# A change to a kernel

A Trainium2 kernel in Tile. Each change is traced through the code before it is run; then its result is given, and at the end why.

## The inputs

From the reference program:

~~~python
D_MODEL = 1024
BATCH = 1
SEQ = 512
DEPTH = 2
SB_HEADS = 4
SB_HEAD_DIM = 128
SB_WIDTH = SB_HEADS * SB_HEAD_DIM
SB_BLOCK = 128
SSM_D_INNER = 3 * D_MODEL // 2
SSM_HEAD_DIM = 64
SSM_HEADS = SSM_D_INNER // SSM_HEAD_DIM
SSM_GROUPS = 8
SSM_STATE = 128
SSM_CONV = 4
SSM_CHUNK = 128
SSM_CONV_DIM = SSM_D_INNER + 2 * SSM_GROUPS * SSM_STATE
FFN_HIDDEN = 2816
NORM_EPS = 1e-6
DT_MIN = 1e-3
DT_MAX = 1e-1
IN_WIDTH = 3 * SB_WIDTH + SSM_D_INNER + SSM_CONV_DIM + SSM_HEADS + 2 * D_MODEL
IN_SPLITS = (
    SB_WIDTH,
    2 * SB_WIDTH,
    3 * SB_WIDTH,
    3 * SB_WIDTH + SSM_D_INNER,
    3 * SB_WIDTH + SSM_D_INNER + SSM_CONV_DIM,
    3 * SB_WIDTH + SSM_D_INNER + SSM_CONV_DIM + SSM_HEADS,
    3 * SB_WIDTH + SSM_D_INNER + SSM_CONV_DIM + SSM_HEADS + D_MODEL,
)
kernel_name = "hybrid_stickbreaking_mamba2_macaron"
_drawn_inputs = setup_inputs
def setup_inputs(seed: int = 0) -> dict:
    key = jax.random.key(seed)
    ks = jax.random.split(key, 24)
    def dense(k, shape, fan_in):
        return jax.random.normal(k, shape, jnp.float32) * (fan_in ** -0.5)
    def gain(k, width):
        return 1.0 + 0.02 * jax.random.normal(k, (DEPTH, width), jnp.float32)
    dt = jnp.exp(jax.random.uniform(ks[8], (DEPTH, SSM_HEADS), jnp.float32,
                                    minval=math.log(DT_MIN), maxval=math.log(DT_MAX)))
    dt_bias = dt + jnp.log(-jnp.expm1(-dt))
    a_log = jnp.log(jax.random.uniform(ks[9], (DEPTH, SSM_HEADS), jnp.float32, minval=1.0, maxval=16.0))
    return {
        "x": jax.random.normal(ks[0], (BATCH, SEQ, D_MODEL), jnp.float32),
        "ffn1_norm": gain(ks[1], D_MODEL),
        "ffn1_w_up": dense(ks[2], (DEPTH, D_MODEL, 2 * FFN_HIDDEN), D_MODEL),
        "ffn1_w_down": dense(ks[3], (DEPTH, FFN_HIDDEN, D_MODEL), FFN_HIDDEN),
        "mix_norm": gain(ks[4], D_MODEL),
        "w_in": dense(ks[5], (DEPTH, D_MODEL, IN_WIDTH), D_MODEL),
        "conv_w": dense(ks[6], (DEPTH, SSM_CONV, SSM_CONV_DIM), SSM_CONV),
        "conv_b": 0.02 * jax.random.normal(ks[7], (DEPTH, SSM_CONV_DIM), jnp.float32),
        "dt_bias": dt_bias,
        "a_log": a_log,
        "d_skip": 1.0 + 0.02 * jax.random.normal(ks[10], (DEPTH, SSM_HEADS), jnp.float32),
        "ssm_norm": gain(ks[11], SSM_D_INNER),
        "w_branch_sb": dense(ks[12], (DEPTH, SB_WIDTH, D_MODEL), SB_WIDTH),
        "w_branch_ssm": dense(ks[13], (DEPTH, SSM_D_INNER, D_MODEL), SSM_D_INNER),
        "w_out": dense(ks[14], (DEPTH, D_MODEL, D_MODEL), D_MODEL),
        "ffn2_norm": gain(ks[15], D_MODEL),
        "ffn2_w_up": dense(ks[16], (DEPTH, D_MODEL, 2 * FFN_HIDDEN), D_MODEL),
        "ffn2_w_down": dense(ks[17], (DEPTH, FFN_HIDDEN, D_MODEL), FFN_HIDDEN),
        "final_norm": 1.0 + 0.02 * jax.random.normal(ks[18], (D_MODEL,), jnp.float32),
    }
def setup_inputs(seed=0):
    import zlib
    import numpy as np
    out = dict(_drawn_inputs(seed))
    spreads = {}
    factors = {'ffn1_norm': 4.034,
     'conv_b': 2.958,
     'd_skip': 7.104,
     'ssm_norm': 4.299,
     'ffn2_norm': 5.583,
     'final_norm': 2.906}
    for name, (base, spread) in spreads.items():
        noise = np.random.default_rng([zlib.crc32(name.encode()), seed]).standard_normal(out[name].shape)
        drawn = base * np.exp(spread * noise) if base else spread * noise
        out[name] = __import__('jax').numpy.asarray(drawn.astype(out[name].dtype))
    for name, factor in factors.items():
        out[name] = (out[name] * factor).astype(out[name].dtype)
    return out
~~~

## The kernel

This version passes the check below. Parts that the changes do not touch are left out, as marked.

~~~python
from contextlib import ExitStack
import concourse.bass as bass
import concourse.tile as tile
from concourse import mybir
from concourse.masks import make_identity
F32 = mybir.dt.float32
F32R = mybir.dt.float32r
I32 = mybir.dt.int32
AF = mybir.ActivationFunctionType
ALU = mybir.AluOpType
PSUM = bass.MemoryType.PSUM
DRAM = bass.MemoryType.DRAM
ENGINES = {mybir.EngineType.PE, mybir.EngineType.Activation, mybir.EngineType.DVE, mybir.EngineType.Pool}
P = 128
SEQ = 512
NT = SEQ // P
DM = 1024
KB = DM // P
DEPTH = 2
SBH = 4
SBW = SBH * P
DIN = 1536
GROUPS = 8
HPG = 3
HD = 64
GW = HPG * HD
HEADS = GROUPS * HPG
FFN = 2816
FB = FFN // P
SLICES = ((0, 8), (8, 16), (16, 22))
EPS = 1e-6
KCONV = 4
OFF_Q, OFF_K, OFF_V = 0, SBW, 2 * SBW
OFF_Z = 3 * SBW
OFF_X = OFF_Z + DIN
OFF_B = OFF_X + DIN
OFF_C = OFF_B + GROUPS * P
OFF_DT = OFF_C + GROUPS * P
OFF_GS = OFF_DT + HEADS
OFF_GM = OFF_GS + DM
G_FFN1, G_MIX, G_FFN2, G_FIN = 0, 8, 16, 24
G_SSM = 32
G_DTB = 44
G_ALOG = G_DTB + 1
G_D = G_ALOG + 1
NPAR = G_D + HEADS
GROUP_ORDER = (3, 4, 0, 1, 2)
EARLY = 6
GATE_AT = {1: "gs", 3: "gm"}
MERGE_ORDER = tuple(range(EARLY, KB)) + tuple(range(EARLY))
NCONV = GROUPS * 4 * (KCONV + 1)
def group_cols(g):
    x0, z0 = OFF_X + g * GW, OFF_Z + g * GW
    b0, c0 = OFF_B + g * P, OFF_C + g * P
    return (list(range(x0, x0 + GW)) + list(range(z0, z0 + GW))
            + list(range(b0, b0 + P)) + list(range(c0, c0 + P)))
def ssm_rows():
    rows = []
    for p in range(GROUPS // 2):
        a, b = 2 * p * GW, (2 * p + 1) * GW
        rows += list(range(a, a + P)) + list(range(b, b + P))
        rows += list(range(a + P, a + GW)) + list(range(b + P, b + GW))
    return rows
def qkv_order():
    yield from (("q", 0), ("k", 0), ("q", 1), ("k", 1), ("v", 0), ("v", 1))
    for h in range(2, SBH):
        yield from (("q", h), ("k", h), ("v", h))
        if h == SBH - 2:
            yield "dt", None
def unit_order(layer):
    def ffn(f):
        for s, (j0, j1) in enumerate(SLICES):
            for j in range(j0, j1):
                yield (layer, f, "gate", j), KB
                yield (layer, f, "up", j), KB
            for m in range(KB):
                yield (layer, f, "down", s, m), j1 - j0
# ... lines 78 to 80 left out
    for g in range(GROUPS):
        for i, c in enumerate(GROUP_ORDER):
            yield (layer, "grp", g, c), KB
            if g < EARLY and i in GATE_AT:
                yield (layer, GATE_AT[i], g), KB
    for m in range(EARLY, KB):
        yield (layer, "gs", m), KB
        yield (layer, "gm", m), KB
    for m in MERGE_ORDER[:2]:
        yield (layer, "bsb", m), SBH
    for i, m in enumerate(MERGE_ORDER):
        yield (layer, "bssm", m, 0), 6
        yield (layer, "bssm", m, 1), 6
# ... lines 94 to 98 left out
def all_units():
    table, off = {}, 0
    for layer in range(DEPTH):
        for key, n in unit_order(layer):
            table[key] = (off, n)
            off += n * P * P
    return table, off
class Builder:
    LOOK = 2
    AHEAD = 4
    PITCH = 5
    ROOM = 3
    SPARE = 2
    def __init__(self, ctx, tc, xT, wflat, par, taps, out):
        self.tc, self.nc = tc, tc.nc
        self.ctx = ctx
        self.xT, self.wflat, self.par, self.taps, self.out = xT, wflat, par, taps, out
        self.units, _ = all_units()
        self.keys = list(self.units)
        self.pos = 0
        self.raw, self.loaded = [], []
        self.count = 0
        self.side = []
        self.xd = None
    def name(self, s):
        self.count += 1
        return f"{s}_{self.count}"
    def t(self, pool, shape, tag, dtype=F32, bufs=None):
        return pool.tile(list(shape), dtype, tag=tag, name=self.name(tag), bufs=bufs)
    def spawn(self, gen, wait=0):
        self.side.append([gen, wait])
    def tick(self):
        for task in list(self.side):
            task[1] -= 1
            if task[1] <= 0:
                try:
                    task[1] = next(task[0])
                except StopIteration:
                    self.side.remove(task)
    def flush(self):
        while self.side:
            self.tick()
    def take(self, tag):
        while not self.room[tag]:
            yield 1
        self.room[tag] -= 1
        return self.t(self.mp, [P, SEQ], tag, bufs=self.ROOM)
    def give(self, *tags):
        for tag in tags:
            self.room[tag] += 1
    def fetch(self, i):
        off, n = self.units[self.keys[i]]
        raw = self.t(self.wraw, [P, KB * P], "wraw")
        self.nc.sync.dma_start(raw[:, :n * P], self.wflat[off:off + n * P * P].rearrange("(p f) -> p f", p=P))
        self.raw.append(raw)
    def convert(self, i):
        nc = self.nc
        key = self.keys[i]
        n = self.units[key][1] * P
        raw, self.raw[i] = self.raw[i], None
        hi = self.t(self.wsp, [P, KB * P], "whi", F32R)
        lo = self.t(self.wsp, [P, KB * P], "wlo", F32R)
        nc.scalar.copy(hi[:, :n], raw[:, :n])
        yield 2
        nc.vector.tensor_tensor(lo[:, :n], raw[:, :n], hi[:, :n].bitcast(F32), op=ALU.subtract)
        self.loaded[i] = (hi, lo)
    def ahead(self):
        last = len(self.keys) - 1
        while len(self.loaded) <= min(self.pos + self.LOOK, last):
            i = len(self.loaded)
            while len(self.raw) <= i:
                self.fetch(len(self.raw))
            self.loaded.append(None)
            self.spawn(self.convert(i))
        while len(self.raw) <= min(self.pos + self.AHEAD, last) and len(self.raw) - len(self.loaded) < 2:
            self.fetch(len(self.raw))
    def unit(self, *key):
        assert self.keys[self.pos] == key, (self.keys[self.pos], key)
        self.ahead()
        w = self.loaded[self.pos]
        assert w is not None, key
        self.loaded[self.pos] = None
        self.pos += 1
        return w
    def mm3(self, ps, a, b, start, stop, **kw):
        mm = self.nc.tensor.matmul
        mm(ps, a[0], b[0], start=start, stop=False, **kw)
        mm(ps, a[1], b[0], start=False, stop=False, **kw)
        mm(ps, a[0], b[1], start=False, stop=stop, **kw)
    def dense(self, ps, w, rhs, k0, k1, start=True, stop=True, each=None):
        for k in range(k0, k1):
            ks = slice((k - k0) * P, (k - k0 + 1) * P)
            self.mm3(ps, (w[0][:, ks], w[1][:, ks]), rhs[k], start and k == k0, stop and k == k1 - 1)
            if each is not None:
                next(each, None)
            self.tick()
    def product(self, rhs, *key):
        ps = self.t(self.pmm, [P, SEQ], "mm")
        self.dense(ps, self.unit(*key), rhs, 0, self.units[key][1])
        return ps
    def project(self, *key, swap=False, aside=False):
        ps = self.t(self.pa, [P, SEQ], "pa") if aside else self.t(self.pmm, [P, SEQ], "mm")
        w, normed = self.unit(*key), self.normed
        if swap and not normed and self.scaled_blocks >= KB // 2:
            new = []
            each = self.swapped(new)
            for _ in range(len(self.hx)):
                next(each)
            self.dense(ps, w, self.h, 0, KB, each=each)
            self.h, self.normed = new, True
        else:
            self.dense(ps, w, self.h, 0, KB)
        return ps, normed
    def swapped(self, new):
        nc = self.nc
        for k in range(KB):
            hi, lo = self.hx[k] if k < len(self.hx) else self.pair(self.hp, ("hhi", "hlo"))
            new.append((hi, lo))
            nc.scalar.copy(hi, self.tt[k])
            nc.vector.tensor_tensor(lo, self.tt[k], hi.bitcast(F32), op=ALU.subtract)
            yield
    def scale_blocks(self, gain):
        while self.rs is None:
            yield 1
        for k in range(KB):
            self.nc.vector.scalar_tensor_tensor(self.tt[k], self.x[k], gain[:, k:k + 1], self.rs,
                                                op0=ALU.mult, op1=ALU.mult)
            self.scaled_blocks = k + 1
            yield 1
    def open_norm(self, tiles, gain):
        self.tt, self.normed, self.scaled_blocks = tiles, False, 0
        self.spawn(self.scale_blocks(gain))
    def split(self, parts, src, scale=None):
        hi, lo = parts
        if scale is None:
            self.nc.scalar.copy(hi, src)
        else:
            self.nc.scalar.activation(hi, src, AF.Copy, scale=scale)
        yield 1
        if scale is None:
            self.nc.vector.tensor_tensor(lo, src, hi.bitcast(F32), op=ALU.subtract)
        else:
            self.nc.vector.scalar_tensor_tensor(lo, src, scale, hi.bitcast(F32), op0=ALU.mult, op1=ALU.subtract)
    def pair(self, pool, tags, shape=(P, SEQ)):
        return tuple(self.t(pool, shape, tag, F32R) for tag in tags)
    def opening_loads(self):
        nc, n = self.nc, KB * P // 2
        self.raw = [self.t(self.wraw, [P, KB * P], "wraw") for _ in range(2)]
        for half in range(2):
            hs = slice(half * n, half * n + n)
            for i, raw in enumerate(self.raw):
                off, _ = self.units[self.keys[i]]
                src = self.wflat[off:off + KB * P * P].rearrange("(p f) -> p f", p=P)
                nc.scalar.dma_start(raw[:, hs], src[:, hs])
        for m in range(KB):
            nc.sync.dma_start(self.x[m], self.xT[m])
    def opening(self, gain):
        nc, n = self.nc, 2 * P
        raws, w = self.raw, []
        self.raw, self.loaded = [None, None], [None, None]
        for _ in raws:
            w.append((self.t(self.wsp, [P, KB * P], "whi", F32R), self.t(self.wsp, [P, KB * P], "wlo", F32R)))
        ps = [self.t(self.pmm, [P, SEQ], "mm") for _ in raws]
        for k in range(KB):
            for i, (raw, (hi, lo)) in enumerate(zip(raws, w)):
                if k % 2 == 0:
                    cs = slice(k * P, k * P + n)
                    nc.scalar.copy(hi[:, cs], raw[:, cs])
                    nc.vector.tensor_tensor(lo[:, cs], raw[:, cs], hi[:, cs].bitcast(F32), op=ALU.subtract)
                if i == 0:
                    for _ in self.norm_split(k, gain):
                        pass
            ks, h = slice(k * P, k * P + P), self.h[k]
            for a, b in ((0, 0), (1, 0), (0, 1)):
                for p, parts in zip(ps, w):
                    nc.tensor.matmul(p, parts[a][:, ks], h[b], start=k + a + b == 0, stop=k == KB - 1 and b == 1)
            if k >= KB - 3 and k % 2:
                self.pos = k // 2 - 2
                self.ahead()
            self.tick()
            self.tick()
        self.pos = 2
        return ps
    def consts(self):
        nc = self.nc
        c = self.cst
        self.ident = c.tile([P, P], F32, name="ident")
        make_identity(nc, self.ident)
        self.ones = c.tile([P, P], F32, name="ones")
        nc.vector.memset(self.ones, 1.0)
        self.eps = c.tile([P, 1], F32, name="eps")
        nc.vector.memset(self.eps, EPS)
        self.nones = c.tile([P, P], F32R, name="nones")
        self.ntri = c.tile([P, P], F32R, name="ntri")
        with self.tc.tile_pool(name="cst_tmp", bufs=1, reuse_waits="tile") as tp:
            neg = tp.tile([P, P], F32, name="neg")
            nc.vector.memset(neg, -1.0)
            nc.vector.tensor_copy(self.nones, neg)
            tri = tp.tile([P, P], F32, name="tri")
            nc.gpsimd.affine_select(out=tri, in_=neg, pattern=[[-1, P]], compare_op=ALU.is_ge, fill=0.0,
                                    base=0, channel_multiplier=1)
            nc.vector.tensor_copy(self.ntri, tri)
    def rsqrt_small(self, v, y):
        eng = self.nc.vector
        t = self.t(self.mp, v.shape, "gnt", bufs=1)
        eng.tensor_scalar(y.bitcast(I32), v.bitcast(I32), -0.5, 1597463007.0, op0=ALU.mult, op1=ALU.add)
        for _ in range(3):
            eng.scalar_tensor_tensor(t, y, -0.5, v, op0=ALU.mult, op1=ALU.mult)
            eng.tensor_tensor(t, t, y, op=ALU.mult)
            eng.scalar_tensor_tensor(y, t, 1.5, y, op0=ALU.add, op1=ALU.mult)
    def norm_start(self):
        self.h = []
        self.rs = None
    def norm_split(self, m, gain):
        nc, x = self.nc, self.x[m]
        hi, lo = self.pair(self.hp, ("hhi", "hlo"))
        nc.scalar.activation(hi, x, AF.Copy, scale=gain[:, m:m + 1])
        yield 1
        nc.vector.scalar_tensor_tensor(lo, x, gain[:, m:m + 1], hi.bitcast(F32), op0=ALU.mult, op1=ALU.subtract)
        self.h.append((hi, lo))
    def norm_square(self, m, last=False):
        nc, x = self.nc, self.x[m]
        if m == 0:
            self.acc = self.t(self.nrm, [P, SEQ], "acc")
            nc.scalar.activation(self.acc, x, AF.Square)
            return
        sq = self.t(self.nrm, [P, SEQ], "sq")
        nc.scalar.activation(sq, x, AF.Square)
        self.parts = [self.acc]
        if last and m == KB - 1:
            self.parts.append(sq)
            return
        yield 1
        eng = nc.gpsimd if self.pos > 2 and m < KB - 1 else nc.vector
        eng.tensor_tensor(self.acc, self.acc, sq, op=ALU.add)
    def norm_end(self, wait):
        nc = self.nc
        yield wait
        ps = self.t(self.ptr, [P, SEQ], "pt")
        for part in self.parts:
            nc.tensor.matmul(ps, self.ones, part, start=part is self.parts[0], stop=part is self.parts[-1])
        yield 3
        y, t = self.t(self.nrm, [P, SEQ], "rs"), self.t(self.nrm, [P, SEQ], "acc")
        v = self.t(self.nrm, [P, SEQ], "sq")
        nc.scalar.activation(y, ps, AF.Ln, scale=1.0 / DM, bias=self.eps)
        nc.scalar.activation(y, y, AF.Exp, scale=-0.5)
        nc.vector.tensor_scalar(v, ps, 1.0 / DM, EPS, op0=ALU.mult, op1=ALU.add)
        yield 2
        nc.vector.tensor_tensor(t, y, v, op=ALU.mult)
        nc.vector.scalar_tensor_tensor(t, t, -0.5, y, op0=ALU.mult, op1=ALU.mult)
        nc.vector.scalar_tensor_tensor(y, t, 1.5, y, op0=ALU.add, op1=ALU.mult)
        self.rs = y
    def scaled(self, r, ps, scale=None):
        nc = self.nc
        while self.rs is None:
            yield 1
        if scale is None:
            nc.vector.tensor_tensor(r, ps, self.rs, op=ALU.mult)
        else:
            nc.vector.scalar_tensor_tensor(r, ps, scale, self.rs, op0=ALU.mult, op1=ALU.mult)
    def gate(self, pg, g, normed):
        nc = self.nc
        if normed:
            nc.scalar.activation(g, pg, AF.Silu)
        else:
            yield from self.scaled(g, pg)
            yield 3
            nc.scalar.activation(g, g, AF.Silu)
            yield 1
            nc.gpsimd.tensor_tensor(g, g, self.rs, op=ALU.mult)
        self.gated[g.name] = True
        yield 1
    def up(self, pu, g, fp, ap, act):
        while not self.gated.pop(g.name, False):
            yield 1
        a = self.t(fp, [P, SEQ], "a")
        self.nc.vector.tensor_tensor(a, pu, g, op=ALU.mult)
        yield 1
        parts = self.pair(ap, ("act", "act"))
        yield from self.split(parts, a)
        act.append(parts)
    def down(self, pd, m, gain, last):
        x = self.x[m]
        self.nc.vector.scalar_tensor_tensor(x, pd, 0.5, x, op0=ALU.mult, op1=ALU.add)
        if last:
            yield from self.x_final(m, gain)
    def x_final(self, m, gain):
        x = self.x[m]
        yield 1
        if gain is not None:
            yield from self.norm_split(m, gain)
        else:
            self.xg.append(self.t(self.fin, [P, SEQ], "xg", bufs=KB))
        if m == 0:
            self.nc.scalar.preload_act_table_set("natural_log_exp_and_others")
        yield from self.norm_square(m, gain is None)
        if gain is None:
            self.nc.scalar.activation(self.xg[m], x, AF.Copy, scale=self.pars[0][:, G_FIN + m:G_FIN + m + 1])
        if self.xd is not None:
            self.nc.sync.dma_start(self.xd[m], x)
        if m == KB - 1:
            yield from self.norm_end(3)
    def ffn(self, layer, f, gain, gain_next):
        tc = self.tc
        with tc.tile_pool(name=f"act{layer}{f}", bufs=18, reuse_waits="tile") as ap, \
                tc.tile_pool(name=f"ffn{layer}{f}", bufs=3, reuse_waits="tile") as fp, \
                tc.tile_pool(name=f"hx{layer}{f}", bufs=self.SPARE, reuse_waits="tile") as hx, \
                tc.tile_pool(name=f"tt{layer}{f}", bufs=KB, reuse_waits="tile") as tp:
            self.hx = [self.pair(hx, ("xhi", "xlo")) for _ in range(self.SPARE)]
            self.gated = {}
            self.open_norm([self.t(tp, [P, SEQ], "tt") for _ in range(KB)], gain)
            for s, (j0, j1) in enumerate(SLICES):
                act = []
                last = s == len(SLICES) - 1
                for j in range(j0, j1):
                    g = self.t(fp, [P, SEQ], "g")
                    if self.pos == 0:
                        (pg, pu), normed = self.opening(gain), False
                        self.spawn(self.gate(pg, g, normed))
                    else:
                        pg, normed = self.project(layer, f, "gate", j)
                        self.spawn(self.gate(pg, g, normed))
                        pu, _ = self.project(layer, f, "up", j, swap=True)
                    self.spawn(self.up(pu, g, fp, ap, act))
                for m in range(KB):
                    ps = self.t(self.pmm, [P, SEQ], "mm")
                    self.dense(ps, self.unit(layer, f, "down", s, m), act, 0, j1 - j0)
                    if last and m == 0:
                        self.norm_start()
                        self.xd = self.t(self.dr, [KB, P, SEQ], "xd") if f == 1 else None
                    self.spawn(self.down(ps, m, gain_next, last))
    def dt_stage(self, layer, ps):
        nc, mp = self.nc, self.mp
        par = self.pars[layer]
        b = [slice(32 * i, 32 * i + 32) for i in range(4)]
        x = yield from self.take("raw")
        nc.vector.tensor_scalar(x, ps, par[:, G_DTB:G_DTB + 1], None, op0=ALU.add)
        restart = self.t(mp, [P, NT, P], "y", bufs=1)
        nc.gpsimd.memset(restart, 1.0)
        nc.gpsimd.memset(restart[:, :, 0:1], 0.0)
        yield 2
        u = yield from self.take("raw")
        nc.scalar.activation(u, x, AF.Abs)
        nc.scalar.activation(u, u, AF.Exp, scale=-1.0)
# ... lines 443 to 485 left out
        nc.vector.tensor_copy(self.tok, pt)
        self.give("raw", "raw", "cv", "cv")
        self.dt_done = True
    def transposed(self, src, n=NT):
        pt = self.t(self.ptr, [P, SEQ], "pt")
        for c in range(n):
            cs = slice(c * P, (c + 1) * P)
            self.nc.tensor.transpose(pt[:, cs], src[:, cs], self.ident)
        return pt[:, :n * P].rearrange("p (c d) -> p c d", d=P)
    def qkv_parts(self, t, ps, normed, parts):
        scale = P ** -0.5 if t == "q" else None
        if normed and t != "v":
            two = self.pair(self.yt, ("yt", "yt"))
            yield from self.split(two, ps, scale)
            parts[t] = two
            return
        r = yield from self.take("raw")
        if normed:
            self.nc.scalar.copy(r, ps)
# ... lines 505 to 513 left out
        yield from self.split(two, r)
        self.give("raw")
        parts[t] = two
    def causal(self, ap, op):
        self.nc.gpsimd.affine_select(out=ap, in_=ap, pattern=[[1, P]], compare_op=op, fill=0.0,
                                     base=0, channel_multiplier=-1)
    def attention(self, h, parts):
        nc, mp = self.nc, self.mp
        while self.attention_on or "k" not in parts:
            yield 1
        self.attention_on = True
        yield 1
        q, k = parts["q"], parts["k"]
        at = [sum(SEQ - i * P for i in range(j)) for j in range(NT + 1)]
        spt = [self.t(mp, [P, at[NT]], "xz", F32R) for _ in range(2)]
        pzs, sps, ws, bufs, ready = {}, {}, {}, {}, set()
        def scores(j):
            n = SEQ - j * P
            js, qs = slice(j * P, (j + 1) * P), slice(j * P, SEQ)
            while not self.scratch_free:
                yield 1
            slot = bufs[j] = self.scratch_free.pop(0)
            e = self.scratch[:, slot, :n]
            pz = pzs[j] = self.t(self.pa, [P, SEQ], "pa")
            self.mm3(pz[:, :n], (k[0][:, js], k[1][:, js]), (q[0][:, qs], q[1][:, qs]), True, True)
            yield 1 if n < 300 else 2
            nc.scalar.activation(e, pz[:, :n], AF.Abs)
            nc.scalar.activation(e, e, AF.Exp, scale=-1.0)
            nc.scalar.activation(e, e, AF.Ln, bias=1.0)
            yield 2 if n < 300 else 3
            nc.vector.scalar_tensor_tensor(e, pz[:, :n], 0.0, e, op0=ALU.max, op1=ALU.add)
            yield 1
            self.causal(e[:, :P], ALU.is_gt)
            yield 1
            yield from self.split([s[:, at[j]:at[j] + n] for s in spt], e)
            yield 2
            sps[j] = [s[:, at[j]:at[j] + n] for s in spt]
        def weights(j):
            n = SEQ - j * P
            while j not in sps:
                yield 1
            pz = pzs[j]
            for i in reversed(range(j, NT)):
                lhs = self.ntri if i == j else self.nones
                for part in sps[i]:
                    nc.tensor.matmul(pz[:, (i - j) * P:n], lhs, part, start=False,
                                     stop=(i == j and part is sps[i][1]), skip_group_check=True)
            yield 1 if n < 300 else 2
            w = self.scratch[:, bufs[j], :n]
            nc.scalar.activation(w, pz[:, :n], AF.Exp)
            yield 1
            self.causal(w[:, :P], ALU.is_gt)
            yield 1
            two = self.pair(mp, [("bT", "cT", "btok", "dec")[j]] * 2, (P, n))
            yield from self.split(two, w)
            self.scratch_free.append(bufs[j])
            ws[j] = two
        self.spawn(scores(3))
        yield 1
        self.spawn(scores(2))
        self.spawn(weights(3))
        self.spawn(weights(2))
        while 3 not in ws:
            yield 1
        self.spawn(scores(1))
        self.spawn(weights(1))
        while 2 not in ws:
            yield 1
        self.spawn(scores(0))
        self.spawn(weights(0))
        while 0 not in sps:
            yield 1
        yield 1
        self.attention_on = False
        while len(ws) < NT or "v" not in parts:
            yield 1
        yield 2
        v = parts["v"]
        po = self.t(self.ptr, [P, SEQ], "pt")
        for j in range(NT):
            self.mm3(po[:, j * P:], (v[0][:, j, :], v[1][:, j, :]), ws[j], j == 0, j == NT - 1,
                     skip_group_check=True)
        yield 2
        two = self.pair(self.yo, ("ohi", "olo"))
        yield from self.split(two, po)
        self.y_sb.append(two)
    def conv_block(self, g, c, ps, proj):
        nc, mp = self.nc, self.mp
        r = yield from self.take("raw")
        u = yield from self.take("cv")
        early = len(self.y_sb) < SBH or not self.dt_done
        src, scale = u, 1.0
        if c == 2:
            if early:
                nc.vector.tensor_copy(u, ps)
            else:
                src = ps
            scale = 0.5
            yield 1
        else:
            k0 = (g * 4 + (0, 1, None, 2, 3)[c]) * (KCONV + 1)
            tap = [self.conv[:, k0 + i:k0 + i + 1] for i in range(KCONV + 1)]
            nc.scalar.activation(u, ps, AF.Identity, scale=tap[KCONV - 1], bias=tap[KCONV])
            yield 2
            for i in range(1, KCONV):
                nc.vector.scalar_tensor_tensor(u[:, i:], ps[:, :SEQ - i], tap[KCONV - 1 - i], u[:, i:],
                                               op0=ALU.mult, op1=ALU.add)
                yield 1
            yield 1
        while len(self.y_sb) < SBH or not self.dt_done:
            yield 1
        nc.scalar.activation(r, src, AF.Tanh, scale=scale)
        yield 1
        if self.cumb is None:
            self.load_cum(0)
        if "xz" not in proj:
            proj["xz"] = self.t(mp, [P, NT, 2 * GW], "xz")
            proj["bT"] = self.t(mp, [P, SEQ], "bT")
            proj["cT"] = self.t(mp, [P, SEQ], "cT")
            proj["btok"] = self.t(mp, [P, NT - 1, P], "btok")
        dst = proj["bT"] if c == 3 else proj["cT"] if c == 4 else u
        nc.vector.scalar_tensor_tensor(dst, r, 1.0, src, op0=ALU.add, op1=ALU.mult)
        yield 2
        if c < 3:
            pt = self.transposed(dst)
            yield 1
            nc.scalar.activation(proj["xz"][:, :, c * P:(c + 1) * P], pt, AF.Copy, scale=0.5 if c == 2 else 1.0)
            yield 1
        elif c == 3:
            pt = self.transposed(dst, NT - 1)
            yield 1
            nc.scalar.copy(proj["btok"], pt)
        self.give("raw", "cv")
        proj["done"].add(c)
    def load_cum(self, g):
        self.cumb = self.t(self.mp, [P, HPG, SEQ], "cumb", bufs=1)
        self.nc.sync.dma_start(self.cumb, self.cum_d[g * HPG:(g + 1) * HPG, :].partition_broadcast(P))
    def ssd_group(self, layer, g, proj):
        nc, mp, tok = self.nc, self.mp, None
        par = self.pars[layer]
        h0 = g * HPG
        while self.ssd_on or not {0, 1, 3, 4} <= proj["done"]:
            yield 1
        tok = self.tok
        self.ssd_on = True
        xz, bt, ct, btok = (proj[k] for k in ("xz", "bT", "cT", "btok"))
        cumb = self.cumb
# ... lines 661 to 664 left out
        def heads(ap):
            return ap.rearrange("p (h d) -> p h d", d=HD)
        def wide(ap):
            return ap.unsqueeze(2).to_broadcast([P, HPG, HD])
        def col(band, c):
            return tok[:, c, 32 * band + h0:32 * band + h0 + HPG]
        def span(c):
            return slice(c * P, (c + 1) * P)
        def prepare(c):
            dec = decs[c] = self.t(mp, [P, HPG, P], "dec")
            x = heads(xz[:, c, :GW])
            if c < NT - 1:
                xws[c] = self.t(mp, [P, HPG, HD], "xw")
                nc.gpsimd.tensor_tensor(xws[c], x, wide(col(3, c)), op=ALU.mult)
            xdts[c] = self.t(mp, [P, HPG, HD], "xdt")
            nc.gpsimd.tensor_tensor(xdts[c], x, wide(col(0, c)), op=ALU.mult)
            for i in range(HPG):
                nc.scalar.activation(dec[:, i, :], cumb[:, i, span(c)], AF.Relu, scale=-1.0,
# ... lines 683 to 704 left out
        def outer(c):
# ... lines 706 to 720 left out
            while 2 not in proj["done"]:
                yield 1
            nc.gpsimd.tensor_tensor(yc, yc, xz[:, c, GW:], op=ALU.mult)
            yield 2
            sq = self.t(mp, [P, GW], "t1")
            nc.scalar.activation(sq, yc, AF.Square, accum_out=ss[:, c:c + 1])
            finished.append(c)
        self.spawn(prepare(0))
# ... lines 729 to 731 left out
        for c in range(NT):
# ... lines 733 to 736 left out
            if c + 2 < NT:
                self.spawn(prepare(c + 2), 1)
            elif c + 2 == NT and g < GROUPS - 1:
                yield 1
                self.load_cum(g + 1)
# ... lines 742 to 750 left out
        tail = self.tail
        yn = yield from self.take("raw")
        yn = yn.rearrange("p (c d) -> p c d", d=P)
        side = slice(HD * (g % 2), HD * (g % 2) + HD)
        nc.vector.tensor_tensor(yn, y[:, :, :P], rstd.unsqueeze(2).to_broadcast([P, NT, P]), op=ALU.mult)
        for c in range(NT):
            nc.scalar.activation(tail[:, c, side], y[:, c, P:], AF.Copy, scale=rstd[:, c:c + 1])
        self.ssd_on = False
        todo = [(yn, 3 * (g // 2) + g % 2)]
        if g % 2:
            todo.append((tail, 3 * (g // 2) + 2))
        for src, blk in todo:
            yield 3
            pt = self.transposed(src.rearrange("p c d -> p (c d)")).rearrange("p c d -> p (c d)")
            if src is yn:
                self.give("raw")
            yield 1
            gain = par[:, G_SSM + blk:G_SSM + blk + 1]
            hi, lo = self.pair(self.yt, ("yt", "yt"))
            nc.scalar.activation(hi, pt, AF.Copy, scale=gain)
            yield 1
            nc.vector.scalar_tensor_tensor(lo, pt, gain, hi.bitcast(F32), op0=ALU.mult, op1=ALU.subtract)
            self.y_ssm[blk] = (hi, lo)
        self.groups_left -= 1
    def sigma(self, ps, r, spill=None):
        yield 1
        self.nc.scalar.activation(r, ps, AF.Tanh, scale=0.5)
        if spill is None:
            self.gated[r.name] = True
        else:
            yield 2
            self.nc.sync.dma_start(spill, r)
    def gated_part(self, ps, r):
        while r.name not in self.gated:
            yield 1
        self.nc.vector.scalar_tensor_tensor(r, r, 1.0, ps, op0=ALU.add, op1=ALU.mult)
    def merge(self, ps, gs, gm, mg):
        yield from self.gated_part(ps, gm)
        self.nc.vector.tensor_tensor(gs, gs, gm, op=ALU.add)
        yield 1
        two = self.pair(mg, ("mhi", "mlo"))
        yield from self.split(two, gs)
        self.merged.append(two)
    def mix_out(self, ps, m, gain):
        x = self.x[m]
        self.nc.vector.scalar_tensor_tensor(x, ps, 0.5, x, op0=ALU.mult, op1=ALU.add)
        yield from self.x_final(m, gain)
    def mixer(self, layer):
# ... lines 799 to 805 left out
        for i in range(4):
            while i == 3 and self.scaled_blocks < KB // 2:
                self.tick()
            first.append(self.project(layer, *order[i], swap=i == 3, aside=i < 2))
        xd, self.xd = self.xd, None
        self.xpool.__exit__(None, None, None)
        with ExitStack() as mix:
            enter = mix.enter_context
            self.yo = enter(tc.tile_pool(name=f"yo{layer}", bufs=SBH, reuse_waits="tile"))
            self.yt = enter(tc.tile_pool(name=f"yt{layer}", bufs=24, reuse_waits="tile"))
            gp = enter(tc.tile_pool(name=f"gates{layer}", bufs=2, reuse_waits="tile"))
            gates, self.gated = {}, {}
            self.gd = self.t(self.dr, [2 * EARLY, P, SEQ], "gd")
            def open_gate(t, m):
                ps, _ = self.project(layer, t, m)
                r = self.t(gp, [P, SEQ], t)
                self.spawn(self.sigma(ps, r, self.gd[2 * m + (t == "gm")] if m < EARLY else None))
                return r
            def branch_sb(m):
                self.spawn(self.gated_part(self.product(self.y_sb, layer, "bsb", m), gates[m][0]))
            with tc.tile_pool(name=f"mp{layer}", bufs=2, reuse_waits="tile") as self.mp:
                self.attention_on, self.ssd_on, self.dt_done = False, False, False
                self.groups_left, self.cumb = GROUPS, None
                self.room = {"raw": self.ROOM, "cv": self.ROOM}
                self.scratch, self.scratch_free = self.t(self.mp, [P, HPG, SEQ], "cumb", bufs=1), list(range(HPG))
                parts = [{} for _ in range(SBH)]
                for i, (t, h) in enumerate(order):
                    if t == "dt":
                        self.spawn(self.dt_stage(layer, self.project(layer, "dt")[0]))
# ... lines 835 to 855 left out
            with tc.tile_pool(name=f"mg{layer}", bufs=KB, reuse_waits="tile") as mg, \
                    tc.tile_pool(name=f"gr{layer}", bufs=2, reuse_waits="tile") as gr:
                self.merged = []
                def refill(i):
                    m = MERGE_ORDER[i]
                    gates[m] = [self.t((gp, gr)[i // 2 % 2], [P, SEQ], t) for t in ("gs", "gm")]
                    for r, src in zip(gates[m], self.gd[2 * m:2 * m + 2]):
                        nc.sync.dma_start(r, src)
                        self.gated[r.name] = True
                def merge(i, ps):
                    yield from self.merge(ps, *gates.pop(MERGE_ORDER[i]), mg)
                    if i + 4 < KB:
                        refill(i + 4)
                refill(2)
                refill(3)
                for i, m in enumerate(MERGE_ORDER):
                    ps = self.t(self.pmm, [P, SEQ], "mm")
                    self.dense(ps, self.unit(layer, "bssm", m, 0), self.y_ssm, 0, 6, stop=False)
                    self.dense(ps, self.unit(layer, "bssm", m, 1), self.y_ssm, 6, 12, start=False)
                    self.spawn(merge(i, ps))
                    if i + 2 < KB:
                        branch_sb(MERGE_ORDER[i + 2])
                gain = self.pars[layer][:, G_FFN2:G_FFN2 + KB]
                for m in range(KB):
                    nc.sync.dma_start(self.x[m], xd[m])
                    ps = self.t(self.pmm, [P, SEQ], "mm")
                    self.dense(ps, self.unit(layer, "out", m), self.merged, 0, KB)
                    if m == 0:
                        self.norm_start()
                    self.spawn(self.mix_out(ps, m, gain))
    def open_x(self):
        self.xpool = self.tc.tile_pool(name=self.name("xpool"), bufs=KB, side="right", reuse_waits="tile")
        xp = self.xpool.__enter__()
        self.x = [self.t(xp, [P, SEQ], "x") for _ in range(KB)]
    def build(self):
        nc, tc, enter = self.nc, self.tc, self.ctx.enter_context
        self.cst = enter(tc.tile_pool(name="cst", bufs=1))
        self.nrm = enter(tc.tile_pool(name="nrm", bufs=1))
        self.hp = enter(tc.tile_pool(name="hp", bufs=KB))
        self.wraw = enter(tc.tile_pool(name="wraw", bufs=3))
        self.wsp = enter(tc.tile_pool(name="wsp", bufs=3))
        self.dr = enter(tc.tile_pool(name="dr", bufs=2, space=DRAM))
        self.pmm = enter(tc.tile_pool(name="pmm", bufs=4, space=PSUM))
        self.pa = enter(tc.tile_pool(name="pa", bufs=2, space=PSUM))
        self.ptr = enter(tc.tile_pool(name="ptr", bufs=2, space=PSUM))
        self.open_x()
        nc.scalar.preload_act_table_set("natural_log_exp_and_others")
        self.pars = [self.cst.tile([P, NPAR], F32, name=f"par{layer}") for layer in range(DEPTH)]
        nc.scalar.dma_start(self.pars[0], self.par[0])
        self.opening_loads()
        nc.scalar.dma_start(self.pars[1], self.par[1])
        self.consts()
        warm = self.t(self.ptr, [P, SEQ], "pt")
        for _ in range(8):
            nc.tensor.matmul(warm[:, :P], self.ones, self.ones, start=True, stop=True)
        self.norm_start()
        for m in range(KB):
            self.spawn(self.norm_square(m), 12 + m)
        self.spawn(self.norm_end(22))
        for layer in range(DEPTH):
            par = self.pars[layer]
            self.ffn(layer, 1, par[:, G_FFN1:G_FFN1 + KB], par[:, G_MIX:G_MIX + KB])
            self.mixer(layer)
            if layer < DEPTH - 1:
                self.ffn(layer, 2, par[:, G_FFN2:G_FFN2 + KB], self.pars[layer + 1][:, G_FFN1:G_FFN1 + KB])
        with tc.tile_pool(name="fin", bufs=KB, reuse_waits="tile") as self.fin:
            self.xg = []
            self.ffn(DEPTH - 1, 2, self.pars[DEPTH - 1][:, G_FFN2:G_FFN2 + KB], None)
            self.flush()
            for m in range(KB):
                nc.vector.tensor_tensor(self.xg[m], self.xg[m], self.rs, op=ALU.mult)
                nc.sync.dma_start(self.out[m], self.xg[m])
        self.xpool.__exit__(None, None, None)
def decoder(tc, xT, wflat, par, taps, out):
    with ExitStack() as ctx:
        with tc.manual_schedule(engines=ENGINES):
            Builder(ctx, tc, xT, wflat, par, taps, out).build()
def lay_out(inputs):
    import numpy as np
# ... lines 935 to 938 left out
    for layer in range(DEPTH):
# ... lines 940 to 944 left out
        for key, n in unit_order(layer):
            kind = key[1] if key[1] not in (1, 2) else key[2]
            if kind in ("gate", "up"):
                w = a[f"ffn{key[1]}_w_up"][layer]
# ... lines 949 to 999 left out
    xT = np.ascontiguousarray(a["x"][0].T).reshape(KB, P, SEQ)
    return {"xT": xT, "wflat": flat, "par": par, "taps": taps}
def kernel(**inputs):
# ... lines 1003 to 1009 left out
    for name, a in lay_out(inputs).items():
        a = _np.ascontiguousarray(a)
        arrays[f"in_{name}_dram"] = a
        args.append(nc.dram_tensor(f"in_{name}_dram", a.shape, _mybir.dt.from_np(a.dtype), kind="ExternalInput").ap())
    out = nc.dram_tensor("out_0_dram", (KB, P, SEQ), _mybir.dt.float32, kind="ExternalOutput").ap()
# ... lines 1015 to 1020 left out
~~~

## The check

Each version is built for the chip and then run in the instruction-level simulator with its race detector on. The run must end, and the outputs must be finite and agree with the reference within bounds. A version can fail by a data race, a semaphore race, a deadlock, NaN or inf, wrong values, a read of memory that it has not written, or a refusal by the build. The simulator fills memory that was never written with NaN and refuses most reads of bytes that still belong to an earlier tile. Tile gives a tile its slot at its first write; tiles of one tag take their slots in the order in which the code first writes them, while other ready work may be reordered; a deadlock over slots is found when the kernel is built.

## Change 1, to the kernel above

~~~diff
--- before.py
+++ after.py
@@ -120,11 +120,16 @@
         self.count = 0
         self.side = []
         self.xd = None
+        self.logs = True
     def name(self, s):
         self.count += 1
         return f"{s}_{self.count}"
     def t(self, pool, shape, tag, dtype=F32, bufs=None):
         return pool.tile(list(shape), dtype, tag=tag, name=self.name(tag), bufs=bufs)
+    def tables(self, logs):
+        if logs and not self.logs:
+            self.nc.scalar.preload_act_table_set("natural_log_exp_and_others")
+        self.logs = logs
     def spawn(self, gen, wait=0):
         self.side.append([gen, wait])
     def tick(self):
@@ -242,15 +247,18 @@
     def pair(self, pool, tags, shape=(P, SEQ)):
         return tuple(self.t(pool, shape, tag, F32R) for tag in tags)
     def opening_loads(self):
-        nc, n = self.nc, KB * P // 2
+        nc, n = self.nc, 2 * P
         self.raw = [self.t(self.wraw, [P, KB * P], "wraw") for _ in range(2)]
-        for half in range(2):
-            hs = slice(half * n, half * n + n)
-            for i, raw in enumerate(self.raw):
-                off, _ = self.units[self.keys[i]]
-                src = self.wflat[off:off + KB * P * P].rearrange("(p f) -> p f", p=P)
-                nc.scalar.dma_start(raw[:, hs], src[:, hs])
-        for m in range(KB):
+        def weights(i, cs):
+            off, _ = self.units[self.keys[i]]
+            src = self.wflat[off:off + KB * P * P].rearrange("(p f) -> p f", p=P)
+            nc.sync.dma_start(self.raw[i][:, cs], src[:, cs])
+        for i in range(2):
+            weights(i, slice(0, n))
+            nc.sync.dma_start(self.x[i], self.xT[i])
+        for i in range(2):
+            weights(i, slice(n, KB * P))
+        for m in range(2, KB):
             nc.sync.dma_start(self.x[m], self.xT[m])
     def opening(self, gain):
         nc, n = self.nc, 2 * P
@@ -272,11 +280,11 @@
             for a, b in ((0, 0), (1, 0), (0, 1)):
                 for p, parts in zip(ps, w):
                     nc.tensor.matmul(p, parts[a][:, ks], h[b], start=k + a + b == 0, stop=k == KB - 1 and b == 1)
-            if k >= KB - 3 and k % 2:
-                self.pos = k // 2 - 2
+            if k == KB - 1:
                 self.ahead()
             self.tick()
             self.tick()
+        self.tick()
         self.pos = 2
         return ps
     def consts(self):
@@ -329,7 +337,7 @@
             self.parts.append(sq)
             return
         yield 1
-        eng = nc.gpsimd if self.pos > 2 and m < KB - 1 else nc.vector
+        eng = nc.gpsimd if self.pos > 8 and m < KB - 1 else nc.vector
         eng.tensor_tensor(self.acc, self.acc, sq, op=ALU.add)
     def norm_end(self, wait):
         nc = self.nc
@@ -359,10 +367,12 @@
     def gate(self, pg, g, normed):
         nc = self.nc
         if normed:
+            self.tables(False)
             nc.scalar.activation(g, pg, AF.Silu)
         else:
             yield from self.scaled(g, pg)
             yield 3
+            self.tables(False)
             nc.scalar.activation(g, g, AF.Silu)
             yield 1
             nc.gpsimd.tensor_tensor(g, g, self.rs, op=ALU.mult)
@@ -390,7 +400,7 @@
         else:
             self.xg.append(self.t(self.fin, [P, SEQ], "xg", bufs=KB))
         if m == 0:
-            self.nc.scalar.preload_act_table_set("natural_log_exp_and_others")
+            self.tables(True)
         yield from self.norm_square(m, gain is None)
         if gain is None:
             self.nc.scalar.activation(self.xg[m], x, AF.Copy, scale=self.pars[0][:, G_FIN + m:G_FIN + m + 1])
@@ -537,6 +547,7 @@
             pz = pzs[j] = self.t(self.pa, [P, SEQ], "pa")
             self.mm3(pz[:, :n], (k[0][:, js], k[1][:, js]), (q[0][:, qs], q[1][:, qs]), True, True)
             yield 1 if n < 300 else 2
+            self.tables(True)
             nc.scalar.activation(e, pz[:, :n], AF.Abs)
             nc.scalar.activation(e, e, AF.Exp, scale=-1.0)
             nc.scalar.activation(e, e, AF.Ln, bias=1.0)
@@ -622,6 +633,7 @@
             yield 1
         while len(self.y_sb) < SBH or not self.dt_done:
             yield 1
+        self.tables(False)
         nc.scalar.activation(r, src, AF.Tanh, scale=scale)
         yield 1
         if self.cumb is None:
@@ -774,6 +786,7 @@
         self.groups_left -= 1
     def sigma(self, ps, r, spill=None):
         yield 1
+        self.tables(False)
         self.nc.scalar.activation(r, ps, AF.Tanh, scale=0.5)
         if spill is None:
             self.gated[r.name] = True
@@ -910,8 +923,8 @@
             nc.tensor.matmul(warm[:, :P], self.ones, self.ones, start=True, stop=True)
         self.norm_start()
         for m in range(KB):
-            self.spawn(self.norm_square(m), 12 + m)
-        self.spawn(self.norm_end(22))
+            self.spawn(self.norm_square(m), 16 + m)
+        self.spawn(self.norm_end(34))
         for layer in range(DEPTH):
             par = self.pars[layer]
             self.ffn(layer, 1, par[:, G_FFN1:G_FFN1 + KB], par[:, G_MIX:G_MIX + KB])
~~~

### Trace

1. Hunks in diff order.
 - `__init__` and `tables`: a new Python flag `self.logs`; a table-set preload on ScalarE, no buffer.
 - `opening_loads`: the first two `wraw` tiles and `x[0..7]` are loaded from the sync queue, with pieces `0:256` and `256:1024`.
 - `opening`: one `ahead()` at k = 7 with `self.pos` still 0, in place of two (k = 5 and k = 7); one more `tick()` at the end. Tags `wraw`, `whi`, `wlo`.
 - `norm_square`: engine choice is now `self.pos > 8`; tags `acc`, `sq`.
 - `gate`, `x_final`, `scores`, `conv_block`, `sigma`: calls of `tables`.
 - `build`: `norm_square` waits go from `12 + m` to `16 + m`, and `norm_end(22)` becomes `norm_end(34)`; tags `pt`, `rs`, `acc`, `sq`.

2. `tables`. The flag starts True, and `build` preloads the log set before any activation. `gate` sets it False before Silu. `x_final` at m = 0 preloads the set if the flag is False. Could a skipped preload leave a wrong set active? The Trainium skill (ScalarE: Activation LUTs) says that the compiler back end puts a load before every activation that needs one, so a skipped preload leaves no wrong set active. No tile is touched.

3. `opening_loads`. Does every byte arrive? For i = 0, 1: `weights(i, slice(0, 256))` and `x[i]`; then `slice(256, 1024)` for both; then x[2..7]. Together that is columns 0..1023 of both raws and all eight x tiles. The x tiles exist, since `self.open_x()` precedes the call. `opening` reads `cs = slice(k*P, k*P + 256)` at k = 0, 2, 4, 6; each range lies within one piece, and Tile orders each read behind its DMA. `self.raw` is assigned before `weights` uses it. Complete.

4. The single `ahead()` at k = 7, pos = 0. `loaded` has 2 entries and `min(0 + 2, last)` is 2, so i = 2: fetch(2), append None, spawn convert(2). Then the raws: length 3, difference 0, so fetch(3); length 4, difference 1, so fetch(4); difference 2 stops. Slots of `wraw` (3): raw 2 in slot 2, raw 3 in slot 0, raw 4 in slot 1. The last reads of raws 0 and 1 were written at k = 6.

5. Is `loaded[2]` set before `unit(.., "gate", 1)` asserts it? convert(2) is spawned with wait 0. First tick after: `hi` copied, yields 2. Second tick: counter 1. Third (the added one): counter 0, `lo` written, `self.loaded[i] = (hi, lo)`. Exactly three ticks lie between, so the assertion holds.

6. Next `ahead()`, pos = 2: loaded grows 3 to 5, spawning convert(3) and convert(4); then fetch(5) and fetch(6). Raw 6 takes the slot of raw 3, whose conversion is written later. Can that block? The DMA of raw 6 sits on the sync queue; convert(3) needs the DMA of raw 3, already ahead on that queue, and a `whi`/`wlo` slot held by the opening weights, whose matmuls are already written. It waits on nothing behind raw 6. No cycle.

7. Tick counts of the norm. `opening` ticks 2 x 8 = 16 times, plus one: 17. `norm_square(0)` runs at tick 16 and writes `acc`. `norm_square(1)` writes `sq` at tick 17 and adds at 18. A middle one, m = 4: sq at 20, add at 21. m = 7: sq at 23, add at 24. With `sq` single-buffered, each add is written before the next square, because the tasks run in list order. All adds use VectorE here, as pos is at most 3. No problem with the values.

8. `norm_end(34)` is spawned with wait 0. Tick 1 runs to `yield wait`, giving a counter of 34; it resumes at tick 1 + 34 = 35. There it writes `nc.tensor.matmul(ps, self.ones, part, ...)`. `yield 3` leads to tick 38 (Ln, Exp, v), and `yield 2` to tick 40, where `self.rs = y`. Before the change these were 23, 26 and 28.

9. Who holds PSUM until `rs`? `pmm` has 4 slots with tag "mm". The opening's `ps` list takes slots 0 and 1 (pg0, pu0). `project(.., "gate", 1)` takes slot 2, `project(.., "up", 1)` slot 3; `aside` is False in both. `project(.., "gate", 2)` is the fifth tile and needs a released slot. The readers of pg0 are in `gate`: `yield from self.scaled(g, pg)`, which loops on `while self.rs is None: yield 1`. pu0 is read by `up` only after `gated` is set, which is later still. So no slot frees before `rs` exists.

10. Where does the fifth tile's first matmul stand relative to the norm matmul? `dense` writes three matmuls and then ticks, 8 times a unit. gate 1: ticks 18 to 25. up 1: ticks 26 to 33; its swap is not taken, since `scaled_blocks` is 0. gate 2, k = 0: three matmuls into the fifth tile, then tick 34. k = 1: three more, then tick 35, which writes the norm matmul. The norm matmul is thus behind six matmuls of gate 2 on TensorE.

11. Could the norm matmul overtake them? `tc.manual_schedule(engines=ENGINES)` names PE, so TensorE keeps the written order. The Trainium skill (TensorE: Matmul & The Clock Gate) says that matmuls stay in program order and only weight loads are pulled ahead. The chain is then: gate 2's first matmul waits for pg0's release; that release waits for VectorE's `tensor_tensor(r, ps, self.rs)`; that waits for `rs`; `rs` reads the norm's `pt` tile; and that matmul stands behind gate 2's first matmul. This is a cycle.

12. Check of the count against the passing code: opening 16 ticks, gate 1 at 17 to 24, up 1 at 25 to 32. The norm matmul came at tick 23, `rs` was set at 28, and pg0's read was written no later than tick 29, ahead of gate 2's first matmul. The same counting closes there, so the method is sound. In the new version the resume would have to fall at tick 33 or earlier merely to put the norm matmul ahead of gate 2; it falls at 35.

13. Can another path break the cycle? Other PSUM pools (`pa`, `ptr`) do not lend slots to "mm". `opening` puts no further ticks in, and no `flush` runs. Nothing else reads pg0.

14. Remaining places. `self.pos > 8` sends later norms' adds to GpSimd on SBUF tiles, which is legal. The `tables` calls in `scores`, `conv_block` and `sigma` touch no memory. The left-out parts of `dt_stage`, `qkv_parts`, `ssd_group` and `mixer` come after the first FFN and do not bear on the cycle.

15. Weighing: loads, conversions and square sums close. The cycle of steps 9 to 11 is fixed by the written order and holds on every timing, with the one assumption that manual scheduling keeps PE in code order. The forecast is a deadlock over the `pmm` slots, expected to be found at build.

Verdict before the run: it deadlocks (chance of passing: 6 in 100).

### Result

The version deadlocked.

~~~text
DeadlockException: Deadlock detected!
Tile mm_74_373 (needed by I-376, InstMatmult from kernel.py::190) is waiting for a slot of tag 'mm' of pool 'pmm' (bufs=4); all of that tag's slots are held by mm_30_172, mm_31_173, mm_56_285, mm_69_341.
Tile wraw_94_477 (needed by I-478, InstDMACopy from kernel.py::157) is waiting for a slot of tag 'wraw' of pool 'wraw' (bufs=3); all of that tag's slots are held by wraw_70_342, wraw_75_374, wraw_83_420.
If the tiles on a line above must be live at the same time, raise bufs= for their tag or give some of them another tag.
  line 1028, in kernel: with _tile.TileContext(nc) as tc:
~~~

## Trying a fix

Steps 8 to 11 found this: `norm_end(34)` puts the norm matmul behind gate 2's first, `mm_74_373`, while `mm_30_172`, `mm_31_173`, `mm_56_285` and `mm_69_341` hold all four `pmm` slots. The `wraw_94_477` line follows from it. Only the final wait needs shortening; the square sums close by tick 24.

~~~diff
--- before.py
+++ after.py
@@ -925,5 +925,5 @@
         for m in range(KB):
             self.spawn(self.norm_square(m), 16 + m)
-        self.spawn(self.norm_end(34))
+        self.spawn(self.norm_end(26))
         for layer in range(DEPTH):
             par = self.pars[layer]
~~~

The norm matmul is written at tick 27, after the last addition at 24, and `rs` is set at 32. The gate tasks read `pg` in that same tick, before gate 2's first matmul, which follows tick 33. All eight scaled blocks exist by tick 39, before up 2 swaps after 41. The margin is one tick; the remaining risk is a second fault elsewhere in the change, since the build stopped here. Chance of passing: 89 in 100.

The patched version passed the check.

The pass confirms that the earlier norm matmul removes the deadlock and that no second fault lay behind it in the check; the patched version was not run on a chip. The patch cures the fault. It gives up eight ticks of the change's delay, though `norm_end` still waits four ticks longer than with 22. Taking the opening's two tiles from `pa` would, by count, also break the cycle.

## Why change 1 failed

The deciding rule is slot release under a kept written order: a matmul that fills a recycled slot must not stand ahead of the matmul on which that slot's release depends. It comes from the code and the message. Before the change, the short final wait protected these lines: the opening's gate product was read before any unit needed a recycled "mm" slot.

On a chip. The build stops while the instructions are being ordered, so no program exists and nothing reaches a chip.

The trace in hindsight. The forecast was right, and steps 8 to 11 decided it. Step 11 rested on the assumption that `manual_schedule` keeps TensorE in code order; the reported deadlock agrees with that. The holders listed in the message confirm step 9's slot count. The failing run does not test the closures for loads, squares and table preloads, but the patched version keeps all of those lines unchanged and passes.

To carry over. When a delay such as `norm_end(34)` moves a matmul later in a manually ordered stream, count ticks to the first matmul that needs a recycled PSUM slot, and check that the moved matmul, if that slot's release depends on it, is still written earlier.
